# A change to a kernel

A Trainium2 kernel in raw Bass. Each change is traced through the code before it is run; then its result is given, and at the end why.

## The inputs

From the reference program:

~~~python
D_MODEL = 1024
BATCH = 1
SEQ = 256
DEPTH = 1
ATTN_HEAD_DIM = 64
ATTN_Q_HEADS = 16
ATTN_KV_HEADS = 2
ATTN_GROUP = ATTN_Q_HEADS // ATTN_KV_HEADS
ATTN_WIDTH = ATTN_Q_HEADS * ATTN_HEAD_DIM
ATTN_KV_WIDTH = ATTN_KV_HEADS * ATTN_HEAD_DIM
WINDOW = 128
ATTN_BLOCK = 128
HGRN_EXPAND = 128
HGRN_HEADS = D_MODEL // HGRN_EXPAND
HGRN_K = HGRN_EXPAND
HGRN_V = D_MODEL // HGRN_HEADS
HGRN_KEY_WIDTH = HGRN_HEADS * HGRN_K
HGRN_WIDTH = HGRN_HEADS * HGRN_V
CHUNK = 64
FFN_HIDDEN = -(-(8 * D_MODEL) // (3 * 256)) * 256
EPS = 1e-6
NEG_INF = -1e30
IN_SPLITS = (ATTN_WIDTH, ATTN_KV_WIDTH, ATTN_KV_WIDTH,
             HGRN_KEY_WIDTH, HGRN_KEY_WIDTH, HGRN_WIDTH, HGRN_WIDTH,
             D_MODEL, D_MODEL)
IN_WIDTH = sum(IN_SPLITS)
D_MIX = D_MODEL
SSD_WIDTH = D_MIX // 2
ATTN_WIDTH_2 = D_MIX - SSD_WIDTH
SSD_HEAD_DIM = 64
SSD_HEADS = SSD_WIDTH // SSD_HEAD_DIM
SSD_GROUPS = 2
SSD_HPG = SSD_HEADS // SSD_GROUPS
SSD_STATE = 128
SSD_CONV = 4
SSD_CHUNK = CHUNK
def setup_inputs(seed=0):
    out = dict(first_inputs(seed))
    for name, value in second_inputs(seed + 1).items():
        if name != "x":
            out[name + "_2"] = value
    return out
def setup_inputs(seed=0):
    import zlib
    import numpy as np
    out = dict(_drawn_inputs(seed))
    spreads = {}
    factors = {'b_in': 5.032,
     'attn_sinks': 8.0,
     'hgrn_lb_logits': 8.0,
     'hgrn_norm_g': 3.268,
     'norm_mix_w_2': 2.731,
     'ssd_conv_b_2': 8.0,
     'ssd_norm_w_2': 3.632,
     'norm_ffn_w_2': 3.052,
     'd_skip_2': 21.665}
    for name, (base, spread) in spreads.items():
        noise = np.random.default_rng([zlib.crc32(name.encode()), seed]).standard_normal(out[name].shape)
        drawn = base * np.exp(spread * noise) if base else spread * noise
        out[name] = __import__('jax').numpy.asarray(drawn.astype(out[name].dtype))
    for name, factor in factors.items():
        out[name] = (out[name] * factor).astype(out[name].dtype)
    return out
~~~

## The kernel

This version passes the check below. Parts that the changes do not touch are left out, as marked.

~~~python
import itertools
from contextlib import ExitStack
import concourse.bass as bass
from concourse import mybir
F32 = mybir.dt.float32
F32R = mybir.dt.float32r
BF16 = mybir.dt.bfloat16
U32 = mybir.dt.uint32
ACT = mybir.ActivationFunctionType
ALU = mybir.AluOpType
AX_X = mybir.AxisListType.X
P = 128
D = 1024
KD = D // P
T = 256
TB = T // P
DH = 64
C = 64
# ... lines 19 to 24 left out
KP = 4
W = 512
# ... lines 27 to 34 left out
def cm_tiles(bank=0):
    return [("cm", bank + m, m * P) for m in range(4)]
def tm_tiles(off, width, bank=2):
    return [("tm", bank + j, off, width, j) for j in range(TB)]
def group(weights, segments, tiles, evac, operand, kblocks=KD, kbase=0):
    head = kblocks % KP
    parts = [(0, head)] * (head > 0) + [(k, KP) for k in range(head, kblocks, KP)]
    return dict(w=weights, seg=segments, tiles=tiles, evac=evac, act=operand, parts=parts, kbase=kbase)
GROUPS = {}
# ... lines 44 to 59 left out
    GROUPS[_name] = group("w_in_2", [(_c, W)], cm_tiles(), "AAAA", "P1")
GROUPS["v2"] = group("w_in_2", [(2568, W)], tm_tiles(0, W), "AA", "P1")
UNITS = [(1, 0, 0, 8, 1), (1, 0, 8, 8, 1), (1, 1, 0, 4, 2), (1, 1, 4, 4, 2), (1, 1, 8, 4, 2), (1, 1, 12, 4, 2),
# ... lines 63 to 72 left out
GATE_OF = {1: 0, 3: 1}
# ... lines 74 to 76 left out
NORM_OF = {"q0": 0, "f0": 1, "xs": 2, "u0": 3}
RES = {1: "out", 2: "down", 3: "oo", 4: "dd"}
# ... lines 79 to 92 left out
        parts = len(GROUPS[name]["parts"])
# ... lines 94 to 156 left out
def build(nc, IN, out):
    TL = timeline()
    panels = [(e[1], e[2]) for e in TL if e[0] == "panel"]
    PIDX = {p: i for i, p in enumerate(panels)}
# ... lines 161 to 171 left out
    with ExitStack() as ctx:
        on = Signals()
        on.a_exp = ctx.enter_context(nc.semaphore("a_exp"))
        on.abc_psum = ctx.enter_context(nc.semaphore("abc_psum"))
        on.ada_done = ctx.enter_context(nc.semaphore("ada_done"))
        on.ada_psum = ctx.enter_context(nc.semaphore("ada_psum"))
        on.adt = ctx.enter_context(nc.semaphore("adt"))
        on.bm_psum = ctx.enter_context(nc.semaphore("bm_psum"))
        on.cb = ctx.enter_context(nc.semaphore("cb"))
        on.cb_psum = ctx.enter_context(nc.semaphore("cb_psum"))
        on.consts = ctx.enter_context(nc.semaphore("consts"))
        on.conv0 = ctx.enter_context(nc.semaphore("conv0"))
        on.conv_done = ctx.enter_context(nc.semaphore("conv_done"))
        on.dsink = ctx.enter_context(nc.semaphore("dsink"))
        on.dt_abs = ctx.enter_context(nc.semaphore("dt_abs"))
        on.dt_e = ctx.enter_context(nc.semaphore("dt_e"))
        on.dt_ln = ctx.enter_context(nc.semaphore("dt_ln"))
        on.dt_psum = ctx.enter_context(nc.semaphore("dt_psum"))
        on.dtw_hi = ctx.enter_context(nc.semaphore("dtw_hi"))
        on.bias_done = ctx.enter_context(nc.semaphore("bias_done"))
        on.biased = ctx.enter_context(nc.semaphore("biased"))
        on.dtw_lo = ctx.enter_context(nc.semaphore("dtw_lo"))
        on.dve_step = ctx.enter_context(nc.semaphore("dve_step"))
        on.esink = ctx.enter_context(nc.semaphore("esink"))
        on.evac_act = ctx.enter_context(nc.semaphore("evac_act"))
        on.evac_dve = ctx.enter_context(nc.semaphore("evac_dve"))
        on.ext_done = ctx.enter_context(nc.semaphore("ext_done"))
        on.ext_out = ctx.enter_context(nc.semaphore("ext_out"))
        on.g_done = ctx.enter_context(nc.semaphore("g_done"))
        on.hE1 = ctx.enter_context(nc.semaphore("hE1"))
        on.hE2 = ctx.enter_context(nc.semaphore("hE2"))
        on.hE3 = ctx.enter_context(nc.semaphore("hE3"))
        on.hE4 = ctx.enter_context(nc.semaphore("hE4"))
        on.hE5 = ctx.enter_context(nc.semaphore("hE5"))
        on.hKk = ctx.enter_context(nc.semaphore("hKk"))
        on.hKp = ctx.enter_context(nc.semaphore("hKp"))
        on.hQp = ctx.enter_context(nc.semaphore("hQp"))
        on.hQq = ctx.enter_context(nc.semaphore("hQq"))
        on.hS = ctx.enter_context(nc.semaphore("hS"))
        on.h_final = ctx.enter_context(nc.semaphore("h_final"))
        on.hat = ctx.enter_context(nc.semaphore("hat"))
        on.hat_psum = ctx.enter_context(nc.semaphore("hat_psum"))
        on.hb_done = ctx.enter_context(nc.semaphore("hb_done"))
        on.hdl = ctx.enter_context(nc.semaphore("hdl"))
        on.hdm = ctx.enter_context(nc.semaphore("hdm"))
        on.hf_log = ctx.enter_context(nc.semaphore("hf_log"))
        on.hfin = ctx.enter_context(nc.semaphore("hfin"))
        on.hk_done = ctx.enter_context(nc.semaphore("hk_done"))
        on.hkt = ctx.enter_context(nc.semaphore("hkt"))
        on.hkt_psum = ctx.enter_context(nc.semaphore("hkt_psum"))
        on.hkv_psum = ctx.enter_context(nc.semaphore("hkv_psum"))
        on.hq_done = ctx.enter_context(nc.semaphore("hq_done"))
        on.hs_done = ctx.enter_context(nc.semaphore("hs_done"))
# ... lines 225 to 231 stand in the diff
        on.pre2_done = ctx.enter_context(nc.semaphore("pre2_done"))
        on.in_w2 = ctx.enter_context(nc.semaphore("in_w2"))
# ... lines 234 to 240 stand in the diff
        on.merged = ctx.enter_context(nc.semaphore("merged"))
        on.mh = ctx.enter_context(nc.semaphore("mh"))
        on.mixed = ctx.enter_context(nc.semaphore("mixed"))
        on.negmax = ctx.enter_context(nc.semaphore("negmax"))
        on.o_bcast = ctx.enter_context(nc.semaphore("o_bcast"))
        on.o_psum = ctx.enter_context(nc.semaphore("o_psum"))
        on.o_sq = ctx.enter_context(nc.semaphore("o_sq"))
        on.out_act = ctx.enter_context(nc.semaphore("out_act"))
        on.out_dve = ctx.enter_context(nc.semaphore("out_dve"))
        on.panel_done = ctx.enter_context(nc.semaphore("panel_done"))
        on.pool_step = ctx.enter_context(nc.semaphore("pool_step"))
        on.probs = ctx.enter_context(nc.semaphore("probs"))
        on.pt_done = ctx.enter_context(nc.semaphore("pt_done"))
        on.pt_psum = ctx.enter_context(nc.semaphore("pt_psum"))
        on.pv_psum = ctx.enter_context(nc.semaphore("pv_psum"))
        on.rt_done = ctx.enter_context(nc.semaphore("rt_done"))
        on.rd_done = ctx.enter_context(nc.semaphore("rd_done"))
        on.scores_done = ctx.enter_context(nc.semaphore("scores_done"))
        on.seg = ctx.enter_context(nc.semaphore("seg"))
        on.seg_exp = ctx.enter_context(nc.semaphore("seg_exp"))
        on.ada_copy = ctx.enter_context(nc.semaphore("ada_copy"))
        on.snh = ctx.enter_context(nc.semaphore("snh"))
        on.snorm_done = ctx.enter_context(nc.semaphore("snorm_done"))
        on.hat_zero = ctx.enter_context(nc.semaphore("hat_zero"))
        on.sq_done = ctx.enter_context(nc.semaphore("sq_done"))
        on.stored = ctx.enter_context(nc.semaphore("stored"))
# ... lines 267 to 273 stand in the diff
        on.uconv_done = ctx.enter_context(nc.semaphore("uconv_done"))
        on.uh_done = ctx.enter_context(nc.semaphore("uh_done"))
        on.ur_zero = ctx.enter_context(nc.semaphore("ur_zero"))
        on.w_hi = ctx.enter_context(nc.semaphore("w_hi"))
        on.w_lo = ctx.enter_context(nc.semaphore("w_lo"))
        on.xc_done = ctx.enter_context(nc.semaphore("xc_done"))
        on.xd = ctx.enter_context(nc.semaphore("xd"))
# ... lines 281 to 285 left out
        on.hg_done = ctx.enter_context(nc.semaphore("hg_done"))
# ... lines 287 to 294 left out
        on.first_lo = ctx.enter_context(nc.semaphore("first_lo"))
        on.in_gain = ctx.enter_context(nc.semaphore("in_gain"))
        on.pre_done = ctx.enter_context(nc.semaphore("pre_done"))
# ... lines 298 to 310 stand in the diff
        on.yT_done = ctx.enter_context(nc.semaphore("yT_done"))
# ... lines 312 to 321 left out
        TILE, USED, EV = {}, {}, {}
        tiles = plain = 0
# ... lines 324 to 349 left out
        p1H = sb("p1H", [P, KD, T], F32R)
        p1L = sb("p1L", [P, KD, T], F32R)
        res = sb("res", [P, TB, D])
# ... lines 353 to 361 left out
        def scr(kb, *dims):
            n = 1
            for d in dims:
                n *= d
            v = arena[:, int((16 + kb) * 256):int((16 + kb) * 256) + n]
            if len(dims) == 1:
                return v
# ... lines 369 to 375 stand in the diff
        SQ = scr(50, 4, T), scr(0, 4, T)
        hQp, hKp, hAT, hKT, hS = scr(0, 4, T), scr(4, 4, T), scr(8, 8, P), scr(12, TB, 512), scr(16, 3, 512)
        GA, GB = scr(22, KD, T), scr(30, KD, T)
        hQ, hK, hB, T1, T2 = scr(38, 4, T), scr(42, 4, T), scr(46, 4, T), scr(50, 4, T), scr(54, 4, T)
        hV, hG = scr(58, TB, 512), scr(62, 4, T)
# ... lines 381 to 389 left out
        sqj, gt, xsq = scr(60, W), scr(62, W), scr(60, D)
        gfin, gout = scr(64, D), scr(40, D)
        HG, OUT = scr(52, TB, D), scr(44, TB, D)
        par = sb("par", [P, NPAR])
        ident, ones = sb("ident", [P, P]), sb("ones", [P, P])
# ... lines 395 to 400 left out
        R0, R1, Ra, Rb = (sb(n, [P, TB]) for n in ("R0", "R1", "Ra", "Rb"))
# ... lines 402 to 407 left out
        GATE = ((acc0[:], acc1[:]), (brow[:, 0:W], brow[:, W:D]))
# ... lines 409 to 413 left out
        RM, NM, DS, ES, SU, RD = (sb(n, [P, 2, 8]) for n in ("RM", "NM", "DS", "ES", "SU", "RD"))
        E5, OS, OR = sb("E5", [P, 4, 4]), sb("OS", [P, TB, 4]), sb("OR", [P, TB, 4])
        dtHL, pairs = sb("dtHL", [P, KD, 16], F32R), sb("pairs", [P, 8])
        dtH, dtL = dtHL[:, :, 0:8], dtHL[:, :, 8:16]
        DT, DR, DA, DE, ADT = (sb(n, [P, TB, 8]) for n in ("DT", "DR", "DA", "DE", "ADT"))
# ... lines 419 to 427 stand in the diff
        pt67 = ps[:, 6:8, :].rearrange("p b n -> p (b n)")
        def pc(name, i=0, n=1):
# ... lines 430 to 436 stand in the diff
            if name[:2] == "ba":
# ... lines 438 to 446 left out
            return on.u_ready, 8 * ("q0", "f0", "xs", "u0").index(name) + k + 1
# ... lines 448 to 454 stand in the diff
            o = (0 if n == 2 else 24) + k
            return mod[:, o:o + 1]
        def turned(t):
            return t.rearrange("p (n q) -> p n q", q=P)[:, :, ::-1]
        def wide(c):
            return slice(c * T, (c + 1) * T)
# ... lines 461 to 468 stand in the diff
                sp.dma_start(raw[:, 0, k, :], first[:, k, 0:W]).then_inc(on.in_w0[k], 16)
                if k == 0:
                    sp.dma_start(par[:], IN["params"]).then_inc(on.in_par, 16)
            for k in range(2):
                sp.dma_start(raw[:, 1, 2 * k:2 * k + 2, :],
                             first[:, KP + 2 * k:KP + 2 * k + 2, 0:W]).then_inc(on.in_w1[k], 16)
            for i, (kind, q) in enumerate(stream):
# ... lines 476 to 479 left out
                if kind == "w":
                    name, part = panels[q]
                    g = GROUPS[name]
                    k0, nk = g["parts"][part]
# ... lines 484 to 509 left out
                if kind == "w" and panels[q] == ("f1", 0):
                    sp.wait_ge(*EV["hi1", 1])
                    sp.dma_start(brow[:], IN["gate_bias"][:, D:2 * D]).then_inc(on.in_bias, 16)
                    sp.wait_ge(on.hs_done, 4)
                    sp.dma_start(gfin, IN["norm_final_g"][0:1, :].partition_broadcast(P)).then_inc(on.in_gain, 16)
                if kind == "w" and panels[q] == ("u4", 0):
                    sp.wait_ge(on.u_ready, 32)
                    sp.dma_start(gout, IN["final_norm_w"][0:1, :].partition_broadcast(P)).then_inc(on.in_gain, 16)
                if kind == "w" and panels[q] == ("q2", 0):
# ... lines 519 to 526 stand in the diff
        def _(pool):
            steps = [0]
            def step(ins):
                steps[0] += 1
                ins.then_inc(on.pool_step, 1)
                pool.wait_ge(on.pool_step, steps[0])
# ... lines 533 to 583 left out
        def _(act):
# ... lines 585 to 611 left out
            def first_hi(q, k, n):
                act.wait_ge((on.in_w1 if q else on.in_w0)[k // n], 16)
                nc.scalar.activation(wH[:, q, k:k + n, :], raw[:, q, k:k + n, :], ACT.Copy).then_inc(on.first_hi, 1)
            def later_hi(n, k, nk=1):
                q = AHEAD + next(PIDX[p] for p in LATER if LATER[p] == n)
                i = SIDX["w", q]
                if k == 0:
                    act.wait_ge(on.raw[i % NRAW], landed[i])
# ... lines 620 to 627 stand in the diff
            def square(n, i, j, piece=None):
# ... lines 629 to 632 left out
                cs = half(i)
                if 2 * i + j == 3 and n == 2 and piece == 1:
                    cs = slice(W + T, D)
                elif 2 * i + j == 3:
                    act.wait_ge(on.res_half, PART[n])
                    nc.scalar.activation(sqj[:, 0:T], res[:, 1, W:W + T], ACT.Square, accum_out=XA[:]).then_inc(on.sq_half, 1)
                    if n == 2:
                        act.wait_ge(on.res_half, PART[n] + 1)
                        nc.scalar.activation(sqj[:, T:W], Y[:, 1, W:W + T], ACT.Square, accum_out=YA[:]).then_inc(on.sq_half, 1)
# ... lines 642 to 649 stand in the diff
                if n == 2:
                    act.wait_ge(on.y_done, 2 * i + j + 1)
                    act.wait_ge(on.sq_done, squares(n, 2 * i + j + 1))
                    nc.scalar.activation(junk, Y[:, j, cs], ACT.Square, accum_out=YS[:, i, j:j + 1]).then_inc(on.ysq_done, 1)
            def root(n, j):
                bias = pre[:, j:j + 1] if n else eps[:, 0:1]
# ... lines 656 to 663 left out
                if n in HALF and j:
                    act.wait_ge(on.pre2_done, HALF[n])
                    bias = pre2[:]
# ... lines 667 to 672 left out
            def store(i, j):
                act.wait_ge(on.rd_done, 8 + j + 1)
                act.wait_ge(on.hg_done, 2 * i + j + 1)
                nc.scalar.activation(OUT[:, j, half(i)], HG[:, j, half(i)], ACT.Copy,
                                     scale=R1[:, j:j + 1]).then_inc(on.out_act, 1)
            def norm(n):
                table(ACT.Sqrt)
                for j in range(TB):
# ... lines 681 to 687 left out
                        square_x(j)
# ... lines 689 to 698 stand in the diff
                for k in range(KD):
# ... lines 700 to 707 left out
                    elif n == 2 and k in (2, 3):
# ... lines 709 to 723 stand in the diff
                if n == 2:
                    act.wait_ge(on.sum_final, 1)
                    nc.scalar.activation(Ra[:], Ra[:], ACT.Sqrt, scale=1.0 / D, bias=eps[:, 0:1]).then_inc(on.rt_final, 1)
            def evac(name):
                g = name.rstrip("0123456789")
                i = int(name[len(g):] or 0)
                def each(dst, f, **kw):
                    for m, t in enumerate(GROUPS[name]["tiles"]):
                        if GROUPS[name]["evac"][m] == "A":
                            act.wait_ge(on.tile_done, TILE[name, m])
                            bias = {a: b(m) if callable(b) else b for a, b in kw.items()}
# ... lines 735 to 827 left out
            for e in TL:
# ... lines 829 to 958 left out
                elif k == "ysum":
                    table(ACT.Ln)
                    act.wait_ge(on.yss, 1)
                    nc.scalar.activation(sT[:, 0], ysum, ACT.Ln, scale=1.0 / 512, bias=eps[:, 0:1]).then_inc(on.yln, 1)
                    act.wait_ge(on.yln, 1)
# ... lines 964 to 970 stand in the diff
            v = nc.vector
            steps = [0]
            def step(ins):
                steps[0] += 1
                ins.then_inc(on.dve_step, 1)
                dve.wait_ge(on.dve_step, steps[0])
            def tt(o, a, b, op):
                return v.tensor_tensor(o, a, b, op)
            def stt(o, a, s, b, op0, op1):
                return v.scalar_tensor_tensor(out=o, in0=a, scalar=s, in1=b, op0=op0, op1=op1)
            def split_lo(q):
                i = SIDX["w", q]
                nk = GROUPS[panels[q][0]]["parts"][panels[q][1]][1]
# ... lines 984 to 1005 left out
            def first_lo(q, k, n, last):
                dve.wait_ge(on.first_hi, k + 1 if q == 0 else KP + k // n + 1)
                tt(wL[:, q, k:k + n, :], raw[:, q, k:k + n, :], wH[:, q, k:k + n, :].bitcast(F32),
                   ALU.subtract).then_inc(on.w_lo if last else on.first_lo, 1)
# ... lines 1010 to 1023 left out
            def sum2(j):
                dve.wait_ge(on.ysq_done, 3 + j)
                stt(S2[:, j:j + 1], XS[:, 1, j:j + 1], EPS, YS[:, 1, j:j + 1], ALU.mult, ALU.add).then_inc(on.s2_done, 1)
            def turn_over(n, j):
                dve.wait_ge(on.rt_done, 2 * n + j + 1)
                v.reciprocal(R1[:, j:j + 1], R0[:, j:j + 1]).then_inc(on.rd_done, 1)
            def read_ada(i):
                c = 4 * ADA_COL[SUM_OF[i]]
                dve.wait_ge(on.ada_psum, 2 * i + 2)
# ... lines 1033 to 1079 stand in the diff
                    tt(Ra[:], XS[:, 0, :], XS[:, 1, :], ALU.add).then_inc(on.sum_final, 1)
            def scaled(i, j):
                dve.wait_ge(on.rd_done, 8 + j + 1)
                dve.wait_ge(on.hg_done, 2 * i + j + 1)
                v.tensor_scalar(OUT[:, j, half(i)], HG[:, j, half(i)], R1[:, j:j + 1], None, ALU.mult).then_inc(on.out_dve, 1)
            def last_tile(name, n):
                left, right = res[:, 1, W:W + T], res[:, 1, W + T:D]
                o, o2 = ps[:, GROUPS[name]["tiles"][1][1], :], ps[:, 6, 0:T]
                dve.wait_ge(on.half_done, HALF[n])
                if n < 3:
# ... lines 1090 to 1099 left out
                    if n == 2:
                        dve.wait_ge(*EV[name, 1])
                        tt(Y[:, 1, W + T:D], right, gfin[:, W + T:D], ALU.mult).then_inc(on.y_done, 1)
                        turn_over(n, 0)
                else:
                    g = GATE[n - 3][1]
                    dve.wait_ge(*EV[name, 0])
                    if n == 3:
# ... lines 1108 to 1124 stand in the diff
                    step(stt(pre2[:], pre2[:], 1.0 / D, pre[:, 1:2], ALU.mult, ALU.add))
                    dve.wait_ge(on.sq_done, squares(2, 4))
# ... lines 1127 to 1135 stand in the diff
                if name in ("q0", "q1", "q2"):
# ... lines 1137 to 1161 left out
                elif g == "bh":
                    for m in range(4):
                        dve.wait_ge(on.tile_done, TILE[name, m])
                        tt(GB[:, 4 * i + m], ps[:, 4 * i + m, 0:T], GB[:, 4 * i + m], ALU.mult).then_inc(on.evac_dve, 1)
                        dve.wait_ge(on.evac_dve, EV[name, m][1])
                        tt(GA[:, 4 * i + m], GB[:, 4 * i + m], GA[:, 4 * i + m], ALU.add).then_inc(on.mixed, 1)
                elif g in ("out", "down", "oo", "dd"):
                    n = {"out": 1, "down": 2, "oo": 3, "dd": 4}[g]
                    if n >= 3 and i == 0:
# ... lines 1171 to 1176 stand in the diff
                        dve.wait_ge(on.tile_done, TILE[name, j])
                        if n < 3:
                            tt(hb, o, hb, ALU.add).then_inc(on.evac_dve, 1)
                        else:
                            if i or j:
                                dve.wait_ge(*EV[f"{g}{i}" if j else f"{g}0", 1 - j])
                            elif n == 4:
                                dve.wait_ge(*EV["oo1", 1])
# ... lines 1185 to 1245 left out
            for e in TL:
# ... lines 1247 to 1262 left out
                elif k == "rest":
                    if e[3] != NU1:
                        half_lo(PIDX[e[1:3]] + AHEAD, 1, e[3])
# ... lines 1266 to 1268 left out
                    evac(e[1])
# ... lines 1270 to 1276 stand in the diff
                    v.tensor_scalar(negb[:], pc("b_in", 18, 8), -1.0, None, ALU.mult)
# ... lines 1278 to 1282 left out
                    tt(dtL, dtw, dtH.bitcast(F32), ALU.subtract).then_inc(on.dtw_lo, 1)
# ... lines 1284 to 1485 left out
                elif k == "snorm":
                    dve.wait_ge(on.yz, 4)
                    dve.wait_ge(on.yrt, 1)
                    def low(t):
                        dve.wait_ge(on.snh, t + 1)
                        tt(pyL[:, t], sY[:, t], pyH[:, t].bitcast(F32), ALU.subtract).then_inc(on.snorm_done, 1)
# ... lines 1492 to 1505 left out
        def _(pe):
# ... lines 1507 to 1532 stand in the diff
                mm(ps[:, 3 if i else 2 * g, :], ones[:], ACC[10 * g + i], start=True, stop=True).then_inc(on.gate_psum, 1)
            def ada_row(i):
                for x in range(4):
                    pe.wait_ge(on.w_lo, SIDX["ada", 2 * (SUM_OF[i] + x) + 1] + 1)
                    last = mm(adaps(i)[0][ROWS * x:ROWS * (x + 1)], ones[:, 0:ROWS], ACC[SUM_OF[i] + x],
# ... lines 1538 to 1549 left out
            def panel(name, part):
                q = PIDX[name, part]
                g = GROUPS[name]
                k0, nk = g["parts"][part]
# ... lines 1554 to 1564 stand in the diff
                        return last
                    for x, (wt, at_) in enumerate(((wH, aH), (wH, aL), (wL, aH))):
# ... lines 1567 to 1573 stand in the diff
                        else:
                            last = mm(ps[:, t[1], 0:t[3]], at_[:, k0 + k, t[4] * P:(t[4] + 1) * P],
                                      wt[:, slot, k, t[2]:t[2] + t[3]], start=st, stop=en)
# ... lines 1577 to 1597 left out
                elif part == 0 and name in FIRST_USE:
                    for k in range(nk):
# ... lines 1600 to 1614 left out
                        if early:
# ... lines 1616 to 1627 stand in the diff
                            last = product(t, k, 0 if final and m == 1 and name in HALVES else None)
                        if final and m == 1 and name in HALVES:
                            last.then_inc(on.half_done, 1)
                            pe.wait_ge(*HALVES[name])
# ... lines 1632 to 1640 left out
            for e in TL:
# ... lines 1642 to 1644 left out
                elif k == "norm":
# ... lines 1646 to 1674 stand in the diff
                    ada_turn(e[1])
                elif k == "scores":
                    u = e[1]
                    kind, n, h0, nh, nk = UNITS[u]
# ... lines 1679 to 1690 left out
                    ks = slice(0, nk * P) if n else slice(0, P)
# ... lines 1692 to 1823 left out
                elif k == "sA":
# ... lines 1825 to 1829 left out
                    for h in range(4):
                        for j in range(TB):
                            last = mm(a[:, h, j * P:(j + 1) * P], ADT[:, j, 4 * g + h:4 * g + h + 1].broadcast_to([P, P]),
                                      CL[:], start=True, stop=True)
# ... lines 1834 to 1844 stand in the diff
# ... lines 1845 to 1847 left out
                    mm(ps[:, 6, 0:T], XC[:, 4 + g, 0:P], XC[:, 6 + g, :], start=True, stop=True)
# ... lines 1849 to 1899 left out
~~~

## The check

Each version is built for the chip and then run in the instruction-level simulator with its race detector on. The run must end, and the outputs must be finite and agree with the reference within bounds. A version can fail by a data race, a semaphore race, a deadlock, NaN or inf, wrong values, a read of memory that it has not written, or a refusal by the build. The simulator fills memory that was never written with NaN and refuses most reads of bytes that still belong to an earlier tile. The race detector takes semaphore waits and drains, with what follows from them, as order. Queue order serves between TensorE's matmuls and transposes, except in the row-tile case below; on another engine it does not order a compute instruction's write after an earlier compute instruction's read, whatever the distance. It also counts as data races, when nothing orders them, two engines on one PSUM bank and 32-partition quadrant, reads included; two matmuls from different row tiles of one tiling mode into one bank and quadrant; and two Pool instructions in which different Q7 cores both read or both write the same 16 partitions, the cores being counted from each operand's start partition. A wait on an engine's compute instruction covers its earlier compute instructions. Most reads of SBUF or PSUM bytes last written under another tensor's name are refused, padding included.

## Change 1, to the kernel above

~~~diff
--- before.py
+++ after.py
@@ -225,7 +225,6 @@
         on.hsh = ctx.enter_context(nc.semaphore("hsh"))
         on.in_R2 = ctx.enter_context(nc.semaphore("in_R2"))
         on.in_brow = ctx.enter_context(nc.semaphore("in_brow"))
-        on.un0_copy = ctx.enter_context(nc.semaphore("un0_copy"))
         on.half_done = ctx.enter_context(nc.semaphore("half_done"))
         on.res_half = ctx.enter_context(nc.semaphore("res_half"))
         on.sq_half = ctx.enter_context(nc.semaphore("sq_half"))
@@ -234,7 +233,7 @@
         on.in_dtw = ctx.enter_context(nc.semaphore("in_dtw"))
         on.in_par = ctx.enter_context(nc.semaphore("in_par"))
         on.in_rel = ctx.enter_context(nc.semaphore("in_rel"))
-        on.in_x = [ctx.enter_context(nc.semaphore(f"in_x{j}")) for j in range(TB)]
+        on.in_x = [ctx.enter_context(nc.semaphore(f"in_x{b}")) for b in range(3)]
         on.lb_diff = ctx.enter_context(nc.semaphore("lb_diff"))
         on.lb_sig = ctx.enter_context(nc.semaphore("lb_sig"))
         on.c_silu = ctx.enter_context(nc.semaphore("c_silu"))
@@ -267,7 +266,8 @@
         on.sy = ctx.enter_context(nc.semaphore("sy"))
         on.sy_psum = ctx.enter_context(nc.semaphore("sy_psum"))
         on.tile_done = ctx.enter_context(nc.semaphore("tile_done"))
-        on.tmp_done = ctx.enter_context(nc.semaphore("tmp_done"))
+        on.un_done = ctx.enter_context(nc.semaphore("un_done"))
+        on.us_done = ctx.enter_context(nc.semaphore("us_done"))
         on.u_ready = ctx.enter_context(nc.semaphore("u_ready"))
         on.u_silu = ctx.enter_context(nc.semaphore("u_silu"))
         on.uconv0 = ctx.enter_context(nc.semaphore("uconv0"))
@@ -298,13 +298,11 @@
         on.s2_done = ctx.enter_context(nc.semaphore("s2_done"))
         on.ysq_done = ctx.enter_context(nc.semaphore("ysq_done"))
         on.y_done = ctx.enter_context(nc.semaphore("y_done"))
-        on.rb_copy = ctx.enter_context(nc.semaphore("rb_copy"))
         on.aks = ctx.enter_context(nc.semaphore("aks"))
         on.pn = ctx.enter_context(nc.semaphore("pn"))
         on.o_gain = ctx.enter_context(nc.semaphore("o_gain"))
         on.o_r = ctx.enter_context(nc.semaphore("o_r"))
         on.yln = ctx.enter_context(nc.semaphore("yln"))
-        on.rb_psum = ctx.enter_context(nc.semaphore("rb_psum"))
         on.dt_raw = ctx.enter_context(nc.semaphore("dt_raw"))
         on.dt_row = ctx.enter_context(nc.semaphore("dt_row"))
         on.ut_psum = ctx.enter_context(nc.semaphore("ut_psum"))
@@ -369,7 +367,7 @@
             names = "abc"[:len(dims)]
             return v.rearrange(f"p ({' '.join(names)}) -> p {' '.join(names)}", **dict(zip(names[1:], dims[1:])))
         vrow, dtw, ext = scr(10, P), scr(10.5, KD, 8), scr(40, 384)[0:8]
-        Y, TMP = scr(52, TB, D), scr(44, KD, T)
+        Y, US = scr(52, TB, D), scr(44, TB, D)
         aQ, aK, aKS, aV = scr(0, KD, T), scr(8, T), scr(66, T), scr(9, TB, P)
         PT = [scr(16, 8, P)] * 7 + [scr(22, 8, P), scr(26, 8, P)]
         PR = [scr(8, 8, P) if u == 7 else scr(12, 8, P) for u in range(9)]
@@ -419,9 +417,9 @@
         nega, Bs = sb("nega", [P, 8]), sb("Bs", [P, 6, 8])
         ext_dram = nc.dram_tensor("ext_dram", (8, 384), F32).ap()
         ps = ctx.enter_context(nc.psum_tensor("ps", [P, 8, 512], F32))
-        ysum, rb = ps[:, 7, 0:T], ps[:, 7, T:2 * T]
-        rbs = scr(69, T)
-        adarow = TMP[:, 0:2].rearrange("p a n -> p (a n)"), scr(60, W)
+        ysum = ps[:, 7, 0:T]
+        un_full = (scr(62, T), scr(63, T), scr(69, T))
+        adarow = scr(44, W), scr(60, W)
         def adaps(i):
             return ps[:, (7, 0)[i], :], ps[:, (7, 6)[i], :]
         sc45 = ps[:, 4:6, :].rearrange("p b n -> p (b n)")
@@ -430,7 +428,7 @@
             return par[:, PAR[name][0] + i:PAR[name][0] + i + n]
         FIRST_USE = ("q0", "ba0", "bh0", "out0", "f0", "down0", "xs", "oo0", "u0", "dd0")
         OPND = {"P1": (p1H, p1L), "PY": (pyH, pyL), "Z": (zH, zL)}
-        HALVES = {"out1": EV["bh1", 2], "down1": (on.tmp_done, 16), "oo1": (on.pt_done, 9), "dd1": EV["u9", 2]}
+        HALVES = {"out1": EV["bh1", 2], "down1": (on.u_ready, 16), "oo1": (on.pt_done, 9), "dd1": EV["u9", 2]}
         def operand_ready(name, k, j=1):
             if name[:3] == "out":
                 return on.merged, k + 1
@@ -448,7 +446,7 @@
         def half(i):
             return slice(i * W, (i + 1) * W)
         def un(k):
-            return ps[:, 4, wide(1)] if k == 7 else ps[:, 4 + k // 2, wide(k % 2)]
+            return ps[:, 4 + k // 2, wide(k % 2)]
         def gain(n, k):
             return pc(("norm_mix_g", "norm_ffn_g")[n], k) if n < 2 else (am if n == 2 else af)[:, k:k + 1]
         def shift(n, k):
@@ -461,8 +459,8 @@
         block = ctx.enter_context(nc.Block())
         @block.sync
         def _(sp):
-            for j in range(TB):
-                sp.dma_start(res[:, j], IN["x"][0, j * P:(j + 1) * P, :]).then_inc(on.in_x[j], 16)
+            for i in range(2):
+                sp.dma_start(res[:, 0, half(i)], IN["x"][0, 0:P, half(i)]).then_inc(on.in_x[i], 16)
             sp.wait_ge(on.in_x[0], 16)
             first = IN["w_in"][0].rearrange("(k p) n -> p k n", p=P)
             for k in range(KP):
@@ -519,8 +517,8 @@
                     sp.wait_ge(on.ext_out, 16)
                     sp.wait_ge(on.u_ready, 24)
                     sp.dma_start(relb, bass.AP(ext_dram.tensor, 0, [[1, P], [384, 8], [1, T]])).then_inc(on.in_R2, 16)
-            for j, i, ready in ((0, 1, (on.out_act, 1)), (0, 0, (on.out_dve, 1)), (1, 1, (on.out_dve, 2))):
-                sp.wait_ge(*ready)
+            for ready, (j, i) in enumerate(((0, 0), (0, 1), (1, 1))):
+                sp.wait_ge(on.out_dve, ready + 1)
                 sp.dma_start(out[0, j * P:(j + 1) * P, half(i)], OUT[:, j, half(i)]).then_inc(on.stored, 16)
             sp.wait_ge(on.stored, 32 * TB)
         @block.gpsimd
@@ -620,8 +618,10 @@
                     act.wait_ge(*USED[q - NHL])
                 nc.scalar.activation(wH[:, q % NHL, k:k + nk, :], raw[:, i % NRAW, k:k + nk, :],
                                      ACT.Copy).then_inc(on.later_hi if k < KP - 1 else on.w_hi, 1)
+            act.dma_start(res[:, 1], IN["x"][0, P:2 * P, :]).then_inc(on.in_x[2], 16)
             def square_x(j):
-                act.wait_ge(on.in_x[j], 16)
+                for b in ((0, 1), (2,))[j]:
+                    act.wait_ge(on.in_x[b], 16)
                 if j:
                     act.wait_ge(on.sq_done, j)
                 nc.scalar.activation(xsq, res[:, j], ACT.Square, accum_out=XS[:, 1, j:j + 1]).then_inc(on.sq_done, 1)
@@ -642,8 +642,6 @@
                         act.wait_ge(on.sq_half, PART[n] + 1)
                         return
                     cs = slice(W + T, D)
-                    if n == 4:
-                        store(1, 0)
                 junk = sqj[:, cs.start % W:W]
                 act.wait_ge(*EV[f"{RES[n]}{i}", j])
                 nc.scalar.activation(junk, res[:, j, cs], ACT.Square, accum_out=XS[:, i, j:j + 1]).then_inc(on.sq_done, 1)
@@ -689,10 +687,9 @@
                     root(n, j)
                 if n == 4:
                     return
-                act.wait_ge(on.ut_psum, 4 * n + 1)
-                nc.scalar.activation(TMP[:, 0], un(0), ACT.Copy).then_inc(on.un0_copy, 1)
                 if n == 0:
                     first_hi(0, 0, 1)
+                    act.wait_ge(on.in_par, 16)
                 if n in GATE_OF:
                     act.wait_ge(on.gate_psum, 2 * GATE_OF[n] + 1)
                     nc.scalar.activation(GATE[GATE_OF[n]][0], ps[:, 2 * GATE_OF[n], :], ACT.Copy).then_inc(on.gate_done, 1)
@@ -709,15 +706,13 @@
                         later_hi(n, k)
                     if n == 1 and k == KD - 1:
                         table(ACT.Silu)
-                    act.wait_ge(on.tmp_done, 8 * n + k + 1)
-                    if n < 2:
-                        nc.scalar.activation(p1H[:, k], TMP[:, k], ACT.Copy).then_inc(on.uh_done, 1)
-                    else:
-                        nc.scalar.activation(p1H[:, k], TMP[:, k], ACT.Identity,
-                                             bias=shift(n, k)).then_inc(on.uh_done, 1)
-                    if k == 0:
-                        act.wait_ge(on.rb_psum, n + 1)
-                        nc.scalar.activation(rbs, rb, ACT.Copy).then_inc(on.rb_copy, 1)
+                    act.wait_ge(on.ut_psum, 4 * n + k // 2 + 1)
+                    bias = dict(bias=shift(n, k)) if n >= 2 else {}
+                    f = ACT.Identity if n >= 2 else ACT.Copy
+                    nc.scalar.activation(p1H[:, k], un(k), f, scale=gain(n, k), **bias).then_inc(on.uh_done, 1)
+                    if k > 2:
+                        act.wait_ge(on.u_ready, 8 * n + k - 2)
+                    nc.scalar.activation(un_full[k % 3], un(k), f, scale=gain(n, k), **bias).then_inc(on.un_done, 1)
                     if k == 0 and n in GATE_OF:
                         act.wait_ge(on.gate_psum, 2 * GATE_OF[n] + 2)
                         nc.scalar.activation(GATE[GATE_OF[n]][1], ps[:, 3, :], ACT.Copy).then_inc(on.gate_done, 1)
@@ -964,7 +959,7 @@
                     nc.scalar.activation(sT[:, 0], sT[:, 0], ACT.Exp, scale=-0.5).then_inc(on.yrt, 1)
                 elif k == "store":
                     store(0, 1)
-                    act.wait_ge(on.out_act, 2)
+                    act.wait_ge(on.out_act, 1)
                     act.dma_start(out[0, P:2 * P, half(0)], OUT[:, 1, half(0)]).then_inc(on.stored, 16)
         @block.vector
         def _(dve):
@@ -1033,47 +1028,42 @@
                 f = lambda t: t.rearrange("p (c t) -> p c t", t=4)
                 tt(f(mod[:, c:c + 16]), adaps(i)[1].rearrange("p (t c r) -> p c t r", t=4, c=4)[:, :, :, 0],
                    f(pc("b_ada", c, 16)), ALU.add).then_inc(on.ada_done, 1)
+            def scale_tokens(n, j, cs):
+                dve.wait_ge(on.rd_done, 2 * n + j + 1)
+                if n == 0:
+                    for b in ((0, 1), (2,))[j]:
+                        dve.wait_ge(on.in_x[b], 16)
+                elif n == 2:
+                    dve.wait_ge(on.y_done, 3 + j)
+                else:
+                    dve.wait_ge(*EV[f"{RES[n]}1", j])
+                v.tensor_scalar(US[:, j, cs], (Y if n == 2 else res)[:, j, cs], R1[:, j:j + 1], None,
+                                ALU.mult).then_inc(on.us_done, 1)
             def norm(n):
                 if n == 0:
                     turn_over(n, 0)
                 if n == 4:
                     scaled(0, 0)
+                    scaled(1, 0)
+                    turn_over(n, 1)
+                    return
+                scale_tokens(n, 0, half(0))
+                scale_tokens(n, 0, half(1))
                 turn_over(n, 1)
-                if n == 4:
-                    return
+                scale_tokens(n, 1, slice(0, T))
+                scale_tokens(n, 1, slice(T, W))
+                scale_tokens(n, 1, half(1))
                 def low(k):
-                    dve.wait_ge(on.uh_done, 8 * n + k + 1)
-                    if n < 2:
-                        tt(p1L[:, k], TMP[:, k], p1H[:, k].bitcast(F32), ALU.subtract).then_inc(on.u_ready, 1)
-                    else:
-                        stt(p1L[:, k], TMP[:, k], shift(n, k), p1H[:, k].bitcast(F32), ALU.add,
-                            ALU.subtract).then_inc(on.u_ready, 1)
-                if n == 0:
-                    dve.wait_ge(on.in_par, 16)
+                    dve.wait_ge(on.un_done, 8 * n + k + 1)
+                    tt(p1L[:, k], un_full[k % 3], p1H[:, k].bitcast(F32), ALU.subtract).then_inc(on.u_ready, 1)
                 for k in range(KD):
-                    if k in (4, 6, 7):
-                        dve.wait_ge(on.ut_psum, 4 * n + {4: 2, 6: 3, 7: 4}[k])
-                    if k == 0:
-                        dve.wait_ge(on.un0_copy, n + 1)
-                        dve.wait_ge(on.rb_psum, n + 1)
-                    if k == 1:
-                        if n == 0:
-                            first_lo(0, 0, 1, False)
-                        low(0)
-                        dve.wait_ge(on.rb_copy, n + 1)
-                    stt(TMP[:, k], un(k) if k else TMP[:, 0], gain(n, k), rbs if k else rb, ALU.mult,
-                        ALU.mult).then_inc(on.tmp_done, 1)
-                    if k > 1:
-                        low(k - 1)
-                    if n == 0 and 0 < k < 4:
+                    if n == 0 and k < 4:
                         first_lo(0, k, 1, k == 3)
-                    elif n == 0 and k == 5:
-                        first_lo(1, 0, 2, False)
-                    elif n == 0 and k == 6:
-                        first_lo(1, 2, 2, True)
+                    elif n == 0 and k in (5, 6):
+                        first_lo(1, 2 * k - 10, 2, k == 6)
                     elif n == 3 and k in (5, 7) or n == 2 and k == 6:
                         later_lo(n, 0 if k == 5 else 2)
-                low(KD - 1)
+                    low(k)
                 if n == 2:
                     dve.wait_ge(on.pre2_done, HALF[2])
                     step(tt(XS[:, 1, 1:2], XS[:, 1, 1:2], XA[:], ALU.add))
@@ -1108,17 +1098,13 @@
                         step(tt(gt, o, g, ALU.mult))
                         tt(res[:, 1, half(1)], gt, res[:, 1, half(1)], ALU.add).then_inc(on.res_half, 1)
                     else:
-                        step(tt(gt[:, 0:T], o[:, 0:T], g[:, 0:T], ALU.mult))
+                        step(tt(gt[:, 0:T], ps[:, 7, 0:T], g[:, 0:T], ALU.mult))
                         tt(left, gt[:, 0:T], left, ALU.add).then_inc(on.res_half, 1)
-                        step(tt(gt[:, T:W], o[:, T:W], g[:, T:W], ALU.mult))
-                        step(tt(right, gt[:, T:W], right, ALU.add))
-                        turn_over(n, 0)
                     dve.wait_ge(on.res_half, PART[n])
                     dve.wait_ge(on.tile_done, TILE[name, 1])
                     step(tt(gt[:, 0:T], o2, g[:, T:W], ALU.mult))
                     tt(right, gt[:, 0:T], right, ALU.add).then_inc(on.evac_dve, 1)
-                    if n == 3:
-                        turn_over(n, 0)
+                    turn_over(n, 0)
                 dve.wait_ge(on.sq_half, PART[n] + (n == 2))
                 if n == 2:
                     step(stt(pre2[:], XA[:], EPS, YA[:], ALU.mult, ALU.add))
@@ -1127,9 +1113,12 @@
                     stt(pre2[:], XS[:, 1, 1:2], EPS / D, pre2[:], ALU.mult, ALU.add).then_inc(on.pre2_done, 1)
                 else:
                     stt(pre2[:], XA[:], 1.0 / D, pre[:, 1:2], ALU.mult, ALU.add).then_inc(on.pre2_done, 1)
-                if n == 4:
-                    dve.wait_ge(*EV[name, 1])
-                    tt(HG[:, 1, half(1)], res[:, 1, half(1)], gout[:, half(1)], ALU.mult).then_inc(on.hg_done, 1)
+            def all_but_last_part(name, n):
+                whole, o = res[:, 1, half(1)], ps[:, GROUPS[name]["tiles"][1][1], :]
+                dve.wait_ge(*USED[PIDX[name, len(GROUPS[name]["parts"]) - 2]])
+                dve.wait_ge(*EV["dd0", 1])
+                step(tt(gt, o, GATE[n - 3][1], ALU.mult))
+                step(tt(whole, gt, whole, ALU.add))
             def evac(name):
                 g = name.rstrip("0123456789")
                 i = int(name[len(g):] or 0)
@@ -1171,6 +1160,8 @@
                         dve.wait_ge(on.gate_done, 2 * (n - 2))
                     for j in range(TB):
                         hb, o = res[:, j, half(i)], ps[:, GROUPS[name]["tiles"][j][1], :]
+                        if name == "dd1" and not j:
+                            all_but_last_part(name, n)
                         if n in HALF and i and j:
                             last_tile(name, n)
                             continue
@@ -1270,7 +1261,10 @@
                 elif k == "tail":
                     tail(e[1])
                 elif k == "store":
-                    scaled(1, 1)
+                    dve.wait_ge(*EV["dd1", 1])
+                    dve.wait_ge(on.rd_done, 10)
+                    stt(OUT[:, 1, half(1)], res[:, 1, half(1)], R1[:, 1:2], gout[:, half(1)], ALU.mult,
+                        ALU.mult).then_inc(on.out_dve, 1)
                 elif k == "setup":
                     dve.wait_ge(on.a_exp, 1)
                     step(v.tensor_scalar(nega[:], nega[:], -1.0, None, ALU.mult))
@@ -1507,26 +1501,14 @@
             mm = nc.tensor.matmul
             def tr(o, i):
                 return nc.tensor.transpose(o, i, ident[:])
-            def spread(o, column):
-                return mm(o, column.broadcast_to([P, P]), ident[:], start=True, stop=True)
             def warm(count):
                 for _ in range(count):
                     mm(ps[:, 3, 0:P], ident[:], ident[:], start=True, stop=True)
-            def turn(n, ks, js):
+            def turn(ks, js):
                 for k in ks:
                     for j in js:
-                        last = tr(un(k)[:, j * P:(j + 1) * P], (Y if n == 2 else res)[:, j, k * P:(k + 1) * P])
+                        last = tr(un(k)[:, j * P:(j + 1) * P], US[:, j, k * P:(k + 1) * P])
                 return last
-            def stream_in(n, i, j):
-                if n == 0:
-                    pe.wait_ge(on.in_x[j], 16)
-                elif n == 2:
-                    pe.wait_ge(on.y_done, 2 * i + j + 1)
-                else:
-                    pe.wait_ge(*EV[f"{RES[n]}{i}", j])
-            def late_turn(n, k):
-                pe.wait_ge(*((on.rb_copy, n + 1) if k == 6 else (on.tmp_done, 8 * n + 2)))
-                turn(n, (k,), range(TB)).then_inc(on.ut_psum, 1)
             def gate_sum(g, i):
                 pe.wait_ge(on.w_lo, SIDX["ada", (3, 23)[g]] + 1)
                 pe.wait_ge(*EV[("out0", "oo0")[g], 1])
@@ -1554,11 +1536,12 @@
                 aH, aL = (yhH, yhL) if name[:2] == "bh" and part == 0 else OPND[g["act"]]
                 slot = q % NHL
                 final = part == len(g["parts"]) - 1
+                closing = name == "dd1" and part == len(g["parts"]) - 2
                 if q > 1 and not (part == 1 and name in NORM_OF):
                     pe.wait_ge(on.w_lo, SIDX["w", q] + 1)
                 def product(t, k, half_of=None, only=(0, 1, 2)):
                     if half_of is not None:
-                        bank, st = (t[1], False) if half_of == 0 else (6, k == 0)
+                        bank, st = (t[1], False) if half_of == 0 and name != "dd1" else (7 - half_of, k == 0)
                         for x, (wt, at_) in enumerate(((wH, aH), (wH, aL), (wL, aH))):
                             last = mm(ps[:, bank, 0:T], at_[:, k0 + k, P:2 * P], wt[:, slot, k, half_of * T:half_of * T + T],
                                       start=st and x == 0, stop=k == nk - 1 and x == 2)
@@ -1567,7 +1550,7 @@
                         if x not in only:
                             continue
                         st = part == 0 and k == 0 and x == 0
-                        en = final and k == nk - 1 and x == 2
+                        en = k == nk - 1 and x == 2 and (final or closing and t is g["tiles"][1])
                         if t[0] == "cm":
                             last = mm(ps[:, t[1], 0:T], wt[:, slot, k, t[2]:t[2] + P], at_[:, k0 + k, :],
                                       start=st, stop=en)
@@ -1616,12 +1599,15 @@
                             pe.wait_ge(*operand_ready(name, k))
                             for t in g["tiles"]:
                                 last = product(t, k, only=(1,))
-                        if name in NORM_OF and k < 2:
-                            late_turn(NORM_OF[name], 6 + k)
+                        if name == "q0" and k < 2:
+                            pe.wait_ge(on.us_done, 5)
+                            turn((4 + 2 * k, 5 + 2 * k), range(TB)).then_inc(on.ut_psum, 1)
                 else:
                     for m, t in enumerate(g["tiles"]):
                         if part == 0 and (name, m) in BANKFREE:
                             pe.wait_ge(*BANKFREE[name, m])
+                        if final and m == 1 and name == "dd1":
+                            pe.wait_ge(*EV["u9", 3])
                         for k in range(nk):
                             if m == 0 and name in FIRST_USE or name == "oo0":
                                 pe.wait_ge(*operand_ready(name, k0 + k, m))
@@ -1646,29 +1632,25 @@
                     n = e[1]
                     if n == 4:
                         continue
-                    for j in range(TB if n == 0 else 0):
-                        warm(4 - 2 * j)
-                        stream_in(0, 0, j)
-                        last = turn(0, range(4), (j,))
+                    if n == 0:
+                        warm(8)
                     if n in GATE_OF:
                         gate_sum(GATE_OF[n], 0)
+                    pe.wait_ge(on.us_done, 5 * n + 1)
+                    turn(range(4), (0,))
                     if n:
-                        stream_in(n, 0, 0)
-                        stream_in(n, 0, 1)
-                        last = turn(n, range(4), range(TB))
-                    last.then_inc(on.ut_psum, 1)
+                        pe.wait_ge(on.us_done, 5 * n + 2)
+                        pe.wait_ge(*EV[f"{RES[n]}1", 1])
+                        turn(range(4, 8), (0,))
+                    if n in GATE_OF:
+                        gate_sum(GATE_OF[n], 1)
                     if n == 2:
                         ada_row(1)
-                    for j in range(TB):
-                        pe.wait_ge(on.rd_done, 2 * n + j + 1)
-                        last = spread(rb[:, j * P:(j + 1) * P], R1[:, j:j + 1])
-                    last.then_inc(on.rb_psum, 1)
-                    if n in GATE_OF:
-                        gate_sum(GATE_OF[n], 1)
-                    stream_in(n, 1, 1)
-                    turn(n, (4, 5), range(TB)).then_inc(on.ut_psum, 1)
+                    for x in range(4 if n else 2):
+                        pe.wait_ge(on.us_done, 5 * n + min(3 + x, 5))
+                        turn((2 * x, 2 * x + 1), (1,)).then_inc(on.ut_psum, 1)
                     if n == 0:
-                        warm(4)
+                        warm(2)
                 elif k == "ada_row":
                     ada_row(e[1])
                 elif k == "ada_turn":
@@ -1834,11 +1816,11 @@
                     last.then_inc(on.abc_psum, 1)
                     pe.wait_ge(on.xd, 2)
                     if g == 0:
-                        for x, terms in enumerate((((M0, 0),), ((M1, 0),), ((SL, 0),), ((SL, 0), (OL, 1)),
-                                                   ((M0, 1),), ((M1, 1),))):
-                            for y, (mat, j) in enumerate(terms):
-                                last = mm(ps[:, 7, 64 + 8 * x:72 + 8 * x], mat[:], ADT[:, j, :], start=y == 0,
-                                          stop=y == len(terms) - 1)
+                        bm = ps[:, 7, 64:112].rearrange("p (x n) -> p x n", n=8)
+                        mm(bm[:, 0:5:4], M0[:], ADT[:], start=True, stop=True)
+                        mm(bm[:, 1:6:4], M1[:], ADT[:], start=True, stop=True)
+                        mm(bm[:, 2:4], SL[:], ADT[:, 0:1].broadcast_to([P, 2, 8]), start=True, stop=False)
+                        last = mm(bm[:, 3], OL[:], ADT[:, 1, :], start=False, stop=True)
                         last.then_inc(on.bm_psum, 1)
                 elif k == "sC":
                     g = e[1]
~~~

### Trace

1. The hunks, in order.
 - Semaphores: `un0_copy`, `tmp_done`, `rb_copy`, `rb_psum` go. `un_done`, `us_done` and a third `in_x` come.
 - Arena: `US` replaces `TMP` at 44 to 51; `un_full` is 62, 63, 69; `rb` and `rbs` go; `adarow[0]` is `scr(44, W)`.
 - `HALVES["down1"]` becomes `(on.u_ready, 16)`; `un(7)` moves from bank 4 to bank 7.
 - Sync: x arrives in two halves for block 0; ACT loads block 1; the output stores follow `out_dve` 1, 2, 3.
 - ACT: `store(1, 0)` leaves; norm writes `p1H` and `un_full` from PSUM with scale and bias.
 - DVE: `scale_tokens`, new `low`, `all_but_last_part`, dd1 tail, final `stt`.
 - PE: turns read `US`; dd1 halves use banks 7 and 6; four bm matmuls replace seven.

2. Input loads. Block 0 raises `in_x[0]` and `in_x[1]` to 16, block 1 raises `in_x[2]`. `square_x(0)` and `scale_tokens(0, 0, …)` wait on 0 and 1, block 1 on 2. Each semaphore has one DMA, so 16 means all landed, the completion rule the Trainium skill gives. The load is issued on ACT, a legal HWDGE queue.

3. `us_done` counts. Each norm from 0 to 3 gives five: block 0 halves, then block 1 columns 0:256, 256:512, 512:1024. For n=0 PE waits 1, turns k=0..3 of block 0, then waits 3 and 4 for block 1. Panel q0 waits 5 before turning k=4..7. For n=1 the waits are 6, 7, 8, 9, 10, 10. Every slice turned is already scaled. `ut_psum` gains four per norm from 0 to 3 (n=0: two in norm, two in q0), and ACT waits `4n + k//2 + 1`: k=0 needs 1, k=5 needs 3, k=7 needs 4.

4. Can q0 and the norm lock? PE turns k=4,5 after its k=0 products, which need `u_ready` 1 and the first low weight. These need only `ut_psum` 1, `un_done` 1 and `first_hi` 1, and `first_hi(0, 0, 1)` precedes the ACT loop. ACT k=3 waits `u_ready` 1, k=7 waits 5; DVE at k waits `un_done` k+1. For DVE at 5 or 6 waiting on the second panel's `first_hi`, ACT may reach the start of iteration 7 once `u_ready` is 4, already met by then. The printed loop bounds leave no cycle; the exact `first_hi` positions are left out.

5. `un_full` ring. Slot 0 is written at k=0, 3, 6. Before k=3 ACT waits `u_ready` 8n+1, meaning low(0) read it; k=6 waits 8n+4, low(3). The next norm's k=0 follows a `ut_psum` descended from a later `us_done`, behind low(7). Regions 62 and 63 also serve `xsq` and `gt`. `xsq` is finished before R1 exists, hence before `us_done` and `ut_psum`. `gt` is DVE scratch, used before the last `us_done` of norm 3 or after norm 3's reads. The slots close.

6. Operands on ACT. `scale=gain(n, k)` is a [P,1] pointer, and `store` already passes such a scale with Copy. `in_par` moved to ACT, before its first gain read; DVE gets it through `un_done`. `am`/`af` writers are in left-out lines; those written by DVE earlier are ordered by `us_done` through PE to ACT. `low` waits `un_done`, issued after the `p1H` write, and a wait on a compute instruction covers earlier compute instructions of that engine. `p1H` and `p1L` overwrites follow `ut_psum`, hence PE's older panel reads.

7. PSUM in the norms. un(k) fills banks 4, 5, 6, 7 in pairs. While ACT reads bank 4, PE writes bank 5; the PE signal for a bank comes after both token blocks are in it. Banks 6 and 7 for n>0 wait `EV[f"{RES[n]}1", 1]`, so o2 in bank 6 has been read. `gate_sum(…, 1)` into bank 3 now comes after that same wait rather than after `rd_done`; the residual tiles have been evacuated by then. down1's half in bank 6 waits `u_ready` 16, after ACT's norm 1 reads of un(4), un(5).

8. `US` overwrites. The footprint, 44 to 51, is exactly that of `TMP`, and `adarow[0]` keeps its bytes. But writing starts earlier, before the transposes. For n=1 DVE first waits the same block's out1 evacuation, downstream of the attention and HGRN products. For n=2 it waits `y_done`, and Y is disjoint at 52 to 59. Earlier `US` reads are PE transposes preceding those tile signals. No printed reader remains unordered.

9. dd1. In the second-last part tile 1 ends with `stop=True`; DVE waits that panel's USED and `EV["dd0", 1]`, then adds gated bank contents to `res[:, 1, half(1)]`. Final half 0 goes to `7 - 0`, bank 7, with `start` at k=0, x=0; half 1 goes to bank 6 likewise. Bank 7 waits `EV["u9", 3]`, bank 6 `EV["u9", 2]`. Does anything get added twice? The old bank is not touched in the final part, and DVE now reads only bank 7 for left and bank 6 for right. The sums match the old ones by distributing the gate. Half 0 is read after `half_done`, while PE writes a different bank.

10. Could the later `turn_over` block? Right's `evac_dve` comes first, so ACT's last square can run; `turn_over(4, 0)` needs only ACT's root, and `pre2_done` follows for root of block 1. The removed step waits belonged to the removed right add.

11. Outputs. `out_dve` 1 is OUT(0, half 0), 2 is (0, half 1), 3 is the `stt`; the sync tuple order agrees. ACT's `store(0, 1)` gives `out_act` 1. Four stores give 64 = 32*TB. `hg_done` need only reach 3; the final `stt` waits dd1 and `rd_done` 10. `gout` was needed for the HG tiles, so `hg_done` carries its load.

12. bm. `0:5:4` selects 0 and 4, `1:6:4` selects 1 and 5; with ADT of [P,2,8] these equal the old M0, M1 results. SL fills 2 and 3 from block 0, OL adds block 1 to 3. Each `start` clears bits in bank 7, as the Trainium skill's PSUM page states, but not data; SL's write is the last start, so its bits are set when OL accumulates. Column 2 has no `stop` of its own; that page says `last_mm` has no observable effect on hardware.

13. The riskiest new access is the reuse of `un_full` slots; `act.wait_ge(on.u_ready, 8 * n + k - 2)` closes it. The early `US` write is next, held by `rd_done` and the residual waits. Remaining uncertainty lies in left-out bank tables and the positions of weight copies. The forecast is a pass.

Verdict before the run: it passes the check (chance of passing: 80 in 100).

### Result

The version passed the check. It also gave the right result on a Trainium2 chip.

## Why change 1 passed

A near version failed with a data race:

~~~text
PsumBankConflict: PSUM bank conflict (core 0): DVE READ(ps) and the earlier Activation READ(ps) both use PSUM bank 4, partitions 0-31, and nothing orders them: the earlier instruction is Activation instruction #10 and engine DVE is only synchronized with Activation instructions through #8.
Prior Instruction I-536 : ACT Activation wait:S[ut_psum]>=1 out=[dt.float32r@p1H_set+256:[[2048, 128], [1, 256]]] in=[dt.float32@ps_set+2304:[[4096, 128], [1, 256]], 0, dt.float32@par_set+1:[[382, 128], [1, 1]], 0] func=ActivationFunctionType.Copy  update:S[uh_done]++1
[cut]
~~~

From that version to this one:

~~~diff
--- before.py
+++ after.py
@@ -708,9 +708,10 @@
                         table(ACT.Silu)
                     act.wait_ge(on.ut_psum, 4 * n + k // 2 + 1)
-                    if n < 2:
-                        nc.scalar.activation(p1H[:, k], un(k), ACT.Copy, scale=gain(n, k)).then_inc(on.uh_done, 1)
-                    else:
-                        nc.scalar.activation(p1H[:, k], un(k), ACT.Identity, scale=gain(n, k),
-                                             bias=shift(n, k)).then_inc(on.uh_done, 1)
+                    bias = dict(bias=shift(n, k)) if n >= 2 else {}
+                    f = ACT.Identity if n >= 2 else ACT.Copy
+                    nc.scalar.activation(p1H[:, k], un(k), f, scale=gain(n, k), **bias).then_inc(on.uh_done, 1)
+                    if k > 2:
+                        act.wait_ge(on.u_ready, 8 * n + k - 2)
+                    nc.scalar.activation(un_full[k % 3], un(k), f, scale=gain(n, k), **bias).then_inc(on.un_done, 1)
                     if k == 0 and n in GATE_OF:
                         act.wait_ge(on.gate_psum, 2 * GATE_OF[n] + 2)
@@ -1053,22 +1054,8 @@
                 scale_tokens(n, 1, slice(T, W))
                 scale_tokens(n, 1, half(1))
-                def full(k):
-                    dve.wait_ge(on.ut_psum, 4 * n + k // 2 + 1)
-                    if k > 2:
-                        dve.wait_ge(on.u_ready, 8 * n + k - 2)
-                    v.tensor_scalar(un_full[k % 3], un(k), gain(n, k), shift(n, k), ALU.mult, ALU.add).then_inc(on.un_done, 1)
                 def low(k):
-                    dve.wait_ge(on.uh_done, 8 * n + k + 1)
-                    if n < 2:
-                        stt(p1L[:, k], un(k), gain(n, k), p1H[:, k].bitcast(F32), ALU.mult,
-                            ALU.subtract).then_inc(on.u_ready, 1)
-                    else:
-                        dve.wait_ge(on.un_done, 8 * (n - 2) + k + 1)
-                        tt(p1L[:, k], un_full[k % 3], p1H[:, k].bitcast(F32), ALU.subtract).then_inc(on.u_ready, 1)
-                if n >= 2:
-                    full(0)
+                    dve.wait_ge(on.un_done, 8 * n + k + 1)
+                    tt(p1L[:, k], un_full[k % 3], p1H[:, k].bitcast(F32), ALU.subtract).then_inc(on.u_ready, 1)
                 for k in range(KD):
-                    if n >= 2 and k < KD - 1:
-                        full(k + 1)
                     if n == 0 and k < 4:
                         first_lo(0, k, 1, k == 3)
~~~

The place most likely to break was the read of `un(k)` in PSUM banks 4 to 7 during the norm. Two values are needed from it, the rounded `p1H` and the full-precision one for `p1L`. In this version ACT makes both: `nc.scalar.activation(p1H[:, k], un(k), f, ...)` and then `nc.scalar.activation(un_full[k % 3], un(k), f, ...)`. DVE's `low` waits `on.un_done, 8 * n + k + 1` and subtracts from SBUF only, so no DVE read of those banks stands in the norm loop.

In the near version `low` for n < 2 read `un(k)` itself after `uh_done` k+1. Since `un(k)` is `ps[:, 4 + k // 2, wide(k % 2)]`, k=0 and k=1 share bank 4. The message's ACT read writes `p1H_set+256` from `ps_set+2304`, which is k=1, bank 4; the DVE read is likely `low(0)`, whose wait covers only k=0's ACT read. The deciding rule, from the check and the PSUM page, is that two engines on one bank and quadrant conflict, reads included. On the chip the skill page gives the same collision as a hardware error; not run.

The ring of three `un_full` slots is held by `act.wait_ge(on.u_ready, 8 * n + k - 2)`.

The trace in hindsight. Steps 5 to 7 carried the pass, with step 5 closing the slot reuse and step 6 the `un_done` order. Step 7 compared ACT only with PE; it never said that DVE no longer reads these banks in the norm, which is what the near version shows to matter.

Step 4 holds: of `u_ready`, the start of ACT's iteration 7 needs only iteration 6's wait, `u_ready` 4, while iteration 7's own wait is `u_ready` 5, from low(4), which DVE issues before its k=5.

Step 5 is too strong where it says that `xsq` is finished before R1 exists, hence before `us_done`: `root(n, j)` stands in the loop over j, so R1's first column and `us_done` 1 and 2 can come before `square_x(1)` writes `xsq`. The conclusion stands, because `ut_psum` 1 of norm 0 needs `us_done` 3, which follows the root of block 1.

Step 2's unseen-free counts hold. Steps 4, 6 and 8 leaned on left-out lines (`first_hi` positions, `am`/`af` writers, earlier arena users); the simulator pass settles those doubts for the checker, and the chip run gave the right result.

To carry over. When a change moves a PSUM read from one engine to another, check every pair of engines per bank, including reads of the neighbouring tile in the same bank, since a per-tile wait does not separate two tiles that share one.
